# A change to a kernel

A Trainium2 kernel in raw Bass. Each change is traced through the code before it is run; then its result is given, and at the end why.

## The inputs

From the reference program:

~~~python
D_MODEL = 1024
BATCH = 1
SEQ = 256
DEPTH = 2
CONV_WIDTH = D_MODEL // 2
CONV_GROUPS = 8
CONV_KERNEL = 31
N_HEADS = 8
HEAD_DIM = 64
N_KV_HEADS = 2
GQA = N_HEADS // N_KV_HEADS
ATTN_WIDTH = N_HEADS * HEAD_DIM
KV_WIDTH = N_KV_HEADS * HEAD_DIM
MIX_WIDTH = CONV_WIDTH + ATTN_WIDTH
N_BRANCH = 3
IN_WIDTH = 2 * CONV_WIDTH + ATTN_WIDTH + 6 * KV_WIDTH + N_HEADS * N_BRANCH
CMP_BLOCK = 32
CMP_STRIDE = 16
CMP_HIDDEN = 256
SEL_BLOCK = 64
SEL_TOPK = 8
WINDOW = 512
Q_BLOCK = 128
FORCE_BONUS = 1e4
NEG_INF = -1e30
D_FF = 2816
N_EXPERTS = 8
TOP_K = 2
D_FF_EXPERT = 3584
N_DENSE = (DEPTH + 1) // 2
N_MOE = DEPTH // 2
EPS = 1e-6
kernel_name = "hymba_conformer_nsa_moe_block"
_drawn_inputs = setup_inputs
def setup_inputs(seed: int = 0) -> dict:
    key = jax.random.key(seed)
    ks = jax.random.split(key, 32)
    def nrm(k, shape, scale):
        return jax.random.normal(k, shape, jnp.float32) * scale
    L, Dh = DEPTH, HEAD_DIM
    return {
        "x": nrm(ks[0], (BATCH, SEQ, D_MODEL), 1.0),
        "attn_norm_g": 1.0 + nrm(ks[1], (L, D_MODEL), 0.02),
        "w_in": nrm(ks[2], (L, D_MODEL, IN_WIDTH), D_MODEL ** -0.5),
        "conv_dw_w": nrm(ks[3], (L, CONV_KERNEL, CONV_WIDTH), CONV_KERNEL ** -0.5),
        "conv_dw_b": nrm(ks[4], (L, CONV_WIDTH), 0.02),
        "conv_ln_g": 1.0 + nrm(ks[5], (L, CONV_WIDTH), 0.02),
        "conv_ln_b": nrm(ks[6], (L, CONV_WIDTH), 0.02),
        "q_norm_g": 1.0 + nrm(ks[7], (L, Dh), 0.02),
        "k_norm_g": 1.0 + nrm(ks[8], (L, N_BRANCH, Dh), 0.02),
        "cmp_pos_k": nrm(ks[9], (L, CMP_BLOCK, Dh), 0.1),
        "cmp_pos_v": nrm(ks[10], (L, CMP_BLOCK, Dh), 0.1),
        "cmp_k_w1": nrm(ks[11], (L, CMP_BLOCK * Dh, CMP_HIDDEN), (CMP_BLOCK * Dh) ** -0.5),
        "cmp_k_b1": nrm(ks[12], (L, CMP_HIDDEN), 0.02),
        "cmp_k_w2": nrm(ks[13], (L, CMP_HIDDEN, Dh), CMP_HIDDEN ** -0.5),
        "cmp_k_b2": nrm(ks[14], (L, Dh), 0.02),
        "cmp_v_w1": nrm(ks[15], (L, CMP_BLOCK * Dh, CMP_HIDDEN), (CMP_BLOCK * Dh) ** -0.5),
        "cmp_v_b1": nrm(ks[16], (L, CMP_HIDDEN), 0.02),
        "cmp_v_w2": nrm(ks[17], (L, CMP_HIDDEN, Dh), CMP_HIDDEN ** -0.5),
        "cmp_v_b2": nrm(ks[18], (L, Dh), 0.02),
        "w_out": nrm(ks[19], (L, MIX_WIDTH, D_MODEL), MIX_WIDTH ** -0.5),
        "ffn_norm_g": 1.0 + nrm(ks[20], (L, D_MODEL), 0.02),
        "dense_w1": nrm(ks[21], (N_DENSE, D_MODEL, D_FF), D_MODEL ** -0.5),
        "dense_w3": nrm(ks[22], (N_DENSE, D_MODEL, D_FF), D_MODEL ** -0.5),
        "dense_w2": nrm(ks[23], (N_DENSE, D_FF, D_MODEL), D_FF ** -0.5),
        "router_w": nrm(ks[24], (N_MOE, D_MODEL, N_EXPERTS), D_MODEL ** -0.5),
        "moe_w1": nrm(ks[25], (N_MOE, N_EXPERTS, D_MODEL, D_FF_EXPERT), D_MODEL ** -0.5),
        "moe_w3": nrm(ks[26], (N_MOE, N_EXPERTS, D_MODEL, D_FF_EXPERT), D_MODEL ** -0.5),
        "moe_w2": nrm(ks[27], (N_MOE, N_EXPERTS, D_FF_EXPERT, D_MODEL), D_FF_EXPERT ** -0.5),
    }
def setup_inputs(seed=0):
    import zlib
    import numpy as np
    out = dict(_drawn_inputs(seed))
    spreads = {}
    factors = {'q_norm_g': 2.689,
     'k_norm_g': 4.149,
     'cmp_pos_k': 3.113,
     'cmp_k_b1': 8.0,
     'cmp_k_b2': 6.557,
     'cmp_v_b1': 2.822,
     'cmp_v_b2': 3.737}
    for name, (base, spread) in spreads.items():
        noise = np.random.default_rng([zlib.crc32(name.encode()), seed]).standard_normal(out[name].shape)
        drawn = base * np.exp(spread * noise) if base else spread * noise
        out[name] = __import__('jax').numpy.asarray(drawn.astype(out[name].dtype))
    for name, factor in factors.items():
        out[name] = (out[name] * factor).astype(out[name].dtype)
    return out
~~~

## The kernel

This version passes the check below. Parts that the changes do not touch are left out, as marked.

~~~python
from contextlib import ExitStack
import concourse.bass as bass
from concourse import mybir
P = 128
BANK = 512
ALU = mybir.AluOpType
ACT = mybir.ActivationFunctionType
F32 = mybir.dt.float32
F32R = mybir.dt.float32r
I32 = mybir.dt.int32
AX_X = mybir.AxisListType.X
NEG = -1e30
EPS = 1e-6
def hymba_trunk(nc, x, w_in, cmp_k_w1, cmp_v_w1, w_out, dense_w1, dense_w3, dense_w2,
                moe_w1, moe_w3, moe_w2, small, rows, router, out):
    S, D = x.shape
    L = w_in.shape[0]
    CONV = w_out.shape[1] // 2
    HD, KV, G = 64, 2, 4
# ... lines 20 to 22 left out
    NCMP = (S - CMP_BLOCK) // CMP_STRIDE + 1
    CPAD = 32
    MC = CPAD + NCMP
    HID = cmp_k_w1.shape[2]
    FD = dense_w1.shape[1]
    E, FE = moe_w1.shape[0], moe_w1.shape[2]
    NT = S // P
    KD = D // P
    NH = D // BANK
# ... lines 32 to 37 left out
    FCH = FE // BANK
    FB = BANK // P
# ... lines 40 to 42 left out
    col, at = {}, 0
# ... lines 44 to 48 left out
    SLOTS, SLOT, PIECE, RAW, SPLIT = 4, 8 * BANK, 4 * BANK, 7, 3
    DG = 2 * P
    NDG = FD // DG
# ... lines 52 to 63 left out
    slot_of = {key: n for n, key in enumerate(slots)}
    halved = [key for key in slots if key[0] == "win" and key[2] < 2]
    turn_of = {key: len([o for o in slots[:n + 1] if o not in halved and slot_of[o] % SLOTS == n % SLOTS])
               for n, key in enumerate(slots)}
# ... lines 68 to 75 stand in the diff
    MIXED = (((0, 0, P, 0),), ((1, 0, HALF, 0), (2, 0, HALF, HALF)))
    PAIRED = (((0, 0, HALF, 0), (1, 0, HALF, HALF)),)
    WHOLE = (((0, 0, P, 0),), ((0, P, P, 0),))
# ... lines 79 to 97 stand in the diff
        if lead == 0:
            return order
        own = [key for key in order if key[3] == 0 and key[0] != "e2"]
        got, ahead, met = own[:2 * lead], own[2 * lead:], 0
        for key in order:
# ... lines 103 to 111 left out
    FETCH = [fetches(lanes, LEAD if t == 0 else 0) for t, lanes in enumerate(LANES)]
    FETCH_AGAIN = fetches(WHOLE, 0)
    PART = [{key: m for m, key in enumerate(order)} for order in FETCH]
    PART_AGAIN = {key: m for m, key in enumerate(FETCH_AGAIN)}
    def tally(each_turn, again):
        at = [0]
        for n in each_turn:
            at.append(at[-1] + n)
        return at, again
    PARTS = tally([len(order) for order in FETCH], len(FETCH_AGAIN))
    USES = tally([len(uses(lanes)) for lanes in LANES], len(uses(WHOLE)))
# ... lines 123 to 130 stand in the diff
        for t, lanes in enumerate(LANES):
            last = last_uses(lanes)
            for what in FETCH[t]:
# ... lines 134 to 142 left out
    PLACE, FILLED = places()
    ctx = ExitStack()
    with ctx:
        def sb(name, shape, dt=F32):
            return ctx.enter_context(nc.sbuf_tensor(name, shape, dt))
        def sem(name):
            return ctx.enter_context(nc.semaphore(name))
        ring = sb("ring", [P, SLOTS * SLOT])
        SHIFT = 16
        assert SHIFT * 4 == 64
        scratch_phase = ExitStack()
        scratch = scratch_phase.enter_context(nc.sbuf_tensor("scratch", [P, 2 * SPLIT * PIECE + 2 * SHIFT], F32))
# ... lines 155 to 162 left out
        ident = sb("ident", [P, P])
        before = sb("before", [P, P])
# ... lines 165 to 188 left out
        wgt_tab = sb("wgt_tab", [P, NT, 2 * E])
# ... lines 190 to 202 left out
        def carve(sizes):
            at, got = 0, []
# ... lines 205 to 221 left out
        def spare(part, n, end):
            at = taken[part]
# ... lines 224 to 241 left out
        hn_flat = hn[:].rearrange("p i d -> p (i d)")
# ... lines 243 to 252 left out
        def sb_d(name, shape, dt=F32):
            return dense_phase.enter_context(nc.sbuf_tensor(name, shape, dt))
        hT_hi, hT_lo = sb_d("hT_hi", [P, KD, S], F32R), sb_d("hT_lo", [P, KD, S], F32R)
        dact_hi, dact_lo = sb_d("dact_hi", [P, 2, 2, S], F32R), sb_d("dact_lo", [P, 2, 2, S], F32R)
        dsg, dact = sb_d("dsg", [P, 2, 2 * S]), sb_d("dact", [P, 2, 2 * S])
        dense_phase.close()
# ... lines 259 to 265 stand in the diff
        slot_weight = sb_e("slot_weight", [P, 2])
        key, rank, room, extra = sb_e("key", [P, E]), sb_e("rank", [P, E]), sb_e("room", [P, E]), sb_e("extra", [P, E])
        above, perm = sb_e("above", [P, E, E]), sb_e("perm", [P, E, E])
        moved = sb_e("moved", [P, NT, E, E])
# ... lines 270 to 277 stand in the diff
        glu_arrived = [sem(f"glu{h}_arrived") for h in range(2)]
        slot_arrived = [sem(f"slot{s}_arrived") for s in range(SLOTS)]
        piece_arrived = [sem(f"piece{s}_arrived") for s in range(RAW)]
        part_arrived = [sem(f"part{s}_arrived") for s in range(RING)]
# ... lines 282 to 305 left out
        o_psum, mix_ready = sem("o_psum"), sem("mix_ready")
# ... lines 307 to 311 left out
        w_hi_ready, w_lo_ready, w_used = sem("w_hi_ready"), sem("w_lo_ready"), sem("w_used")
# ... lines 313 to 315 left out
        dve_step, act_step = sem("dve_step"), sem("act_step")
        logit_psum, lse_ready, lexp_ready, chosen_ready, pos_psum, trips_ready, eidx_ready, tie_ready = (
            sem("logit_psum"), sem("lse_ready"), sem("lexp_ready"), sem("chosen_ready"), sem("pos_psum"),
            sem("trips_ready"), sem("eidx_ready"), sem("tie_ready"))
        order_ready, iota_ready = sem("order_ready"), sem("iota_ready")
        hback_psum, h_ready = sem("hback_psum"), sem("h_ready")
        sg_ready, act_ready = sem("sg_ready"), sem("act_ready")
# ... lines 323 to 330 stand in the diff
        def place(t):
            return (t + 2) % RAW
        def raw(t):
            return ring[:, place(t) * PIECE:(place(t) + 1) * PIECE]
# ... lines 335 to 350 left out
        def split_part(low, t):
            at = (low * SPLIT + t % SPLIT) * PIECE + SHIFT
# ... lines 353 to 355 left out
        def last_read(key):
            kind, l, c = key
            if kind[0] == "d":
                return w_lo_ready, piece_of[key] + 1
            return {"win": (glu_psum, CC * (l + 1)) if c < 2 else (z_psum, 6 * l + Z_COUNT[c - 2][1]),
                    "cmp": (hid_psum, l + 1),
                    "wout": (wo_psum, 2 * NT * l + NH * (NT - 1) + c + 1)}[kind]
        def wait_slot(eng, kind, l, c):
            n = slot_of[kind, l, c]
            eng.wait_ge(slot_arrived[n % SLOTS], 16 * turn_of[kind, l, c])
# ... lines 366 to 389 stand in the diff
            return slice(n * P + tile[3], n * P + tile[3] + tile[2])
        units = [(0, 0, 0, 4), (0, 1, 0, 4), (1, 0, 0, 2), (1, 0, 2, 2), (1, 1, 0, 2), (1, 1, 2, 2)]
# ... lines 392 to 398 left out
        GLU_BANK = (0, 6, 7, 5)
        Z_COUNT, Z_BANK = ((5, 6), (1, 2), (3, 4)), ((0, 5), (2, 1), (4, 3))
        MEAN_BANK, VAR_BANK, DEV_BANK = (0, 1), (4, 6), (3, 1)
        ZDUP_BANK, HID_BANK, KC_BANK, CS_BANK = (6, 7), 2, 6, 7
        Q_BANK, K_BANK, CPT_BANK, O_BANK = (4, 0), (1, 3), (4, 6), (3, 0)
        Q_TURN, K_TURN, CONV_COUNT = (2, 4), (1, 3), (94, 124)
        S_BANK = ((7, 5), (4, 2), (1, 3), (6, 5), (2, 0), (1, 7))
        PT_BANK = ((0, 7), (4, 5), (4, 6), (5, 6), (5, 6), (0, 7))
# ... lines 407 to 414 stand in the diff
        def _(sp):
            for i in range(NT):
                sp.dma_start(x_sb[:, i, :], x[i * P:(i + 1) * P, :]).then_inc(x_loaded[i], 16)
            tenant = {}
            for key in stream:
                if key in slot_of:
                    n = slot_of[key]
                    parts, dst, arrived = (2 * (n % SLOTS), 2 * (n % SLOTS) + 1), slot(n), slot_arrived[n % SLOTS]
                else:
                    t = piece_of[key]
                    parts, dst, arrived = (place(t),), raw(t), piece_arrived[t % RAW]
                for before_it in dict.fromkeys(tenant[q] for q in parts if q in tenant):
                    sp.wait_ge(*last_read(before_it))
                tenant.update({q: key for q in parts})
                src, k, m = source(*key)
                dst = dst[:, 0:k * m].rearrange("p (k n) -> p k n", k=k)
                if key in halved:
                    sp.dma_start(dst[:, :, 0:S], src[:, :, 0:S]).then_inc(glu_arrived[0], 16)
                    if key[2] == 1:
                        for c in range(2):
                            sp.dma_start(view("win", key[1], c)[:, :, S:BANK],
                                         source("win", key[1], c)[0][:, :, S:BANK]).then_inc(glu_arrived[1], 16)
                else:
                    sp.dma_start(dst, src).then_inc(arrived, 16)
# ... lines 439 to 452 stand in the diff
                for m, (kind, c, half, who) in enumerate(FETCH[t], PARTS[0][t]):
                    s, _, after = PLACE[m]
                    if after is not None:
# ... lines 456 to 463 stand in the diff
                        else:
                            sp.wait_ge(order_ready, 1)
                            r = RANKS[t][who]
                            w[who] = weights(sp.value_load(order_i[0:1, r:r + 1], min_val=0, max_val=E - 1))
                    fetch(w[who], s, kind, c, half)
            sp.wait_ge(trips_ready, 1)
            more = sp.value_load(trips_i[0:1, 0:1], min_val=0, max_val=1)
            with sp.If(more > 0):
                freed = [last_uses(WHOLE)[key] for key in FETCH_AGAIN]
                sp.wait_ge(w_used, BASE + USES[0][TURNS])
# ... lines 474 to 484 stand in the diff
                sp.wait_ge(added, FOUR[0][TURNS - 1] + q + 1)
                sp.dma_start(out[i * P:(i + 1) * P, n * BANK:(n + 1) * BANK],
                             x_sb[:, i, n * BANK:(n + 1) * BANK]).then_inc(stored, 16)
            sp.wait_ge(stored, 16 * NT * NH)
        @block.gpsimd
        def _(pl):
            nc.gpsimd.memset(ident[:], 0.0).then_inc(const_step, 1)
# ... lines 492 to 507 left out
            nc.gpsimd.memset(tie[:, 0:1], float(16 * S * E)).then_inc(tie_ready, 1)
# ... lines 509 to 526 left out
            for l in range(L):
# ... lines 528 to 532 left out
                def squares(h):
                    pl.wait_ge(centred_ready, 2 * l + h + 1)
                    part = slice(2 * h, 2 * h + 2)
# ... lines 536 to 582 left out
        def _(sc):
# ... lines 584 to 608 left out
            for l in range(L):
# ... lines 610 to 785 left out
                if l == 0:
                    for g in range(NDG + 1):
                        if g >= 1:
                            sc.wait_ge(dact_ready, g)
                            if g >= 3:
                                sc.wait_ge(w_used, piece_of["d2", 0, g - 3] + 1)
# ... lines 792 to 794 left out
                        if g < NDG:
                            sc.wait_ge(w_used, piece_of["d1", 0, g] + 1)
                            if g >= 2:
                                sc.wait_ge(dact_ready, g - 1)
                            nc.scalar.activation(dsg[:, g % 2, :], bank[4 + g % 2][:], ACT.Silu).then_inc(dsg_ready, 1)
# ... lines 800 to 802 left out
            for q in range(4):
                i, h = divmod(q, 2)
                sc.wait_ge(hback_psum, q + 1)
                nc.scalar.copy(h_rows[:, i, h * BANK:(h + 1) * BANK], bank[HBACK_BANK[q]][:]).then_inc(h_ready, 1)
            sc.wait_ge(lse_ready, 1)
            nc.scalar.activation(rv[:, 3, :], rv[:, 2, :], ACT.Exp).then_inc(lexp_ready, 1)
            nc.scalar.activation(cstat[:, 1:2], ones[:, 0:1], ACT.Silu)
            def gathered(j, lanes, q):
                sc.wait_ge(xs_psum, nth(j, FOUR, q + 1))
                width = len(lanes) * P
# ... lines 813 to 851 stand in the diff
                turn(t, LANES[t], LANES[t + 1] if t + 1 < TURNS else None)
            sc.wait_ge(trips_ready, 1)
# ... lines 854 to 861 left out
        def _(dv):
# ... lines 863 to 872 left out
            def mean_square(m, i):
                dv.wait_ge(ss_ready, NH * (NT * m + i + 1))
                V.tensor_scalar(ss[:, i:i + 1], half_ms[:, i, 0:1], half_ms[:, i, 1:2], EPS, ALU.add,
                                ALU.add).then_inc(ms_ready, 1)
# ... lines 877 to 907 left out
            def add_to_x(b, i, n):
                part = x_sb[:, i, n * BANK:(n + 1) * BANK]
# ... lines 910 to 1265 left out
            def select_again(j):
                dv.wait_ge(own_psum, nth(j, OWN, 0))
# ... lines 1268 to 1287 left out
                                        op1=ALU.subtract))
            link(V.tensor_reduce(mcount[:, 0:1], order_f[:], AX_X, ALU.max))
            link(V.tensor_scalar(mcount[:, 0:1], mcount[:, 0:1], 0.0, None, ALU.is_gt))
# ... lines 1291 to 1329 stand in the diff
            pe.wait_ge(const_ready, 7)
            def keep_busy(b, n):
                for _ in range(n):
# ... lines 1333 to 1346 left out
            for l in range(L):
# ... lines 1348 to 1355 left out
                def z_product(c, i):
# ... lines 1357 to 1359 left out
                    dst = bank[Z_BANK[c][i]][:, 0:w.shape[2]]
# ... lines 1361 to 1371 left out
                def glu_product(c):
# ... lines 1373 to 1376 left out
                    if c in glu_hi:
                        for half in range(2):
                            pe.wait_ge(glu_lo_ready, 4 * l + 2 * (c - 1) + half + 1)
                            dst, hi, lo = bank[GLU_BANK[c]][:, half * S:(half + 1) * S], glu_hi[c][:, half], glu_lo[c][:, half]
# ... lines 1381 to 1670 left out
                if l == 0:
                    keep_busy(3, 20)
                    pe.wait_ge(hTs_ready, 3)
                    def up(kind, g):
                        t = piece_of[kind, 0, g]
                        pe.wait_ge(w_lo_ready, t + 1)
                        if g >= 2:
                            pe.wait_ge(dact_ready, g - 1)
                        hi, lo = split_views(t, KD)
                        for f in range(2):
                            dst = bank[(4 if kind == "d1" else 6) + g % 2][:, f * S:(f + 1) * S]
                            c = slice(f * P, (f + 1) * P)
                            for k in range(KD):
                                if k == KD // 2:
                                    pe.wait_ge(hTs_ready, 4)
                                T.matmul(dst, hi[:, k, c], hT_hi[:, k, :], start=(k == 0), stop=False)
                                T.matmul(dst, hi[:, k, c], hT_lo[:, k, :], start=False, stop=False)
                                last = T.matmul(dst, lo[:, k, c], hT_hi[:, k, :], start=False, stop=(k == KD - 1))
                        last.then_inc(w_used, 1)
                    def down(g):
                        t = piece_of["d2", 0, g]
                        pe.wait_ge(w_lo_ready, t + 1)
                        pe.wait_ge(dact_lo_ready, g + 1)
                        hi, lo = split_views(t, 2)
                        order = [(f, n, i) for f in range(2) for n in range(NH) for i in range(NT)]
                        if g == NDG - 1:
                            order.sort(key=lambda o: o[2])
                        for f, n, i in order:
                            first, end = g == 0 and f == 0, g == NDG - 1 and f == 1
                            c = slice(n * BANK, (n + 1) * BANK)
                            dst, r = bank[2 * n + i][:], slice(i * P, (i + 1) * P)
                            T.matmul(dst, dact_hi[:, g % 2, f, r], hi[:, f, c], start=first, stop=False)
                            T.matmul(dst, dact_hi[:, g % 2, f, r], lo[:, f, c], start=False, stop=False)
                            last = T.matmul(dst, dact_lo[:, g % 2, f, r], hi[:, f, c], start=False, stop=end)
                            if end and (n, i) == (NH - 1, 0):
                                last.then_inc(dense_done, 1)
                        last.then_inc(w_used, 1)
# ... lines 1708 to 1720 left out
            def gather(lanes, q):
                width = len(lanes) * P
                for k in range(2):
                    kk = 2 * q + k
                    for i in range(NT):
                        last = T.matmul(bank[XS_BANK[q]][:, k * S:k * S + width], h_rows[:, i, kk * P:(kk + 1) * P],
                                        sel[:, i, 0:width], start=(i == 0), stop=(i == NT - 1))
# ... lines 1728 to 1858 stand in the diff
    from concourse import mybir as mb
    from concourse.bass_utils import run_bass_kernel_spmd
    a = {name: np.asarray(v) for name, v in inputs.items()}
    B, S, D = a["x"].shape
    L, P = a["w_in"].shape[0], 128
    HD, KV, G = 64, 2, 4
    def cols(v):
# ... lines 1866 to 1882 left out
    half = wo.shape[1] // 2
# ... lines 1884 to 1899 left out
~~~

## The check

Each version is built for the chip and then run in the instruction-level simulator with its race detector on. The run must end, and the outputs must be finite and agree with the reference within bounds. A version can fail by a data race, a semaphore race, a deadlock, NaN or inf, wrong values, a read of memory that it has not written, or a refusal by the build. The simulator fills memory that was never written with NaN and refuses most reads of bytes that still belong to an earlier tile.

## Change 1, to the kernel above

~~~diff
--- before.py
+++ after.py
@@ -68,8 +68,12 @@
     piece_of = {key: n for n, key in enumerate(pieces)}
     BASE = len(pieces)
     assert E == 8 and BASE % SPLIT == 0
-    RING = 14
-    FIRST_PARTS = (4, 5, 6, 7, 8, 9, 10, 11, 12, 13, 0, 1, 2, 3)
+    RING, EXTRA, RING_AGAIN = 16, 2, 14
+    FIRST_PARTS = (4, 5, 6, 7, 8, 9, 10, 11, 12, 13, 0, 1, 2, 3, 14, 15)
+    SUBS = (2, 2, 2, 1)
+    BLOCKS = len(SUBS)
+    CHUNK = tuple(sum(SUBS[:c]) for c in range(BLOCKS))
+    assert sum(SUBS) == FCH
     HALF, QUARTER = P // 2, P // 4
     SHARED = tuple(((2, n * QUARTER, QUARTER, 0), (n, HALF, QUARTER, QUARTER), (n, 0, QUARTER, HALF),
                     (n, QUARTER, QUARTER, HALF + QUARTER)) for n in range(2))
@@ -79,19 +83,26 @@
     RANKS = ((0, 2, 3), (1, 4, 5), (6, 7))
     LANES = (SHARED, MIXED, PAIRED)
     TURNS = len(LANES)
-    LEAD = 4
+    LEAD = 5
     def readers(lane):
         return tuple(dict.fromkeys(tile[0] for tile in lane))
     def uses(lanes):
         order = []
-        for c in range(FCH + 1):
-            if c < FCH:
-                order += [("e1", c, half, x, n) for n in range(len(lanes)) for half in range(2) for x in readers(lanes[n])]
+        def up(kind, c, n):
+            order.extend((kind, c, part, x, n) for part in range(2 * SUBS[c]) for x in readers(lanes[n]))
+        def down(c, n):
+            order.extend(("e2", c, part, x, n) for part in range(2 * SUBS[c]) for x in readers(lanes[n]))
+        for c in range(BLOCKS):
             for n in range(len(lanes)):
-                if c < FCH:
-                    order += [("e3", c, half, x, n) for half in range(2) for x in readers(lanes[n])]
-                if c >= 1:
-                    order += [("e2", c - 1, half, x, n) for half in range(2) for x in readers(lanes[n])]
+                up("e1", c, n)
+                if c >= 1 and n == len(lanes) - 1 and n > 0:
+                    down(c - 1, 0)
+            for n in range(len(lanes)):
+                up("e3", c, n)
+                if c >= 1 and n == len(lanes) - 1:
+                    down(c - 1, n)
+        for n in range(len(lanes)):
+            down(BLOCKS - 1, n)
         return order
     def fetches(lanes, lead):
         order = list(dict.fromkeys(key[:4] for key in uses(lanes)))
@@ -123,8 +134,8 @@
     STEPS = tally([FCH * len(lanes) for lanes in LANES], FCH * len(WHOLE))
     OWN, FOUR = tally([len(lanes) for lanes in LANES], len(WHOLE)), tally([4] * TURNS, 4)
     COPIED = tally([2 * len(lanes) for lanes in LANES], 2 * len(WHOLE))
+    SUMS = tally([2 * BLOCKS * len(lanes) for lanes in LANES], 2 * BLOCKS * len(WHOLE))
     SELECTS = tally([NT * sum(len(readers(lane)) for lane in lanes) for lanes in LANES], NT * len(WHOLE))
-    assert PARTS[1] % RING == 0
     def places():
         free, got, filled = list(FIRST_PARTS), [], [0] * RING
         until = {}
@@ -259,7 +270,9 @@
         def sb_e(name, shape, dt=F32):
             return expert_phase.enter_context(nc.sbuf_tensor(name, shape, dt))
         h_rows = sb_e("h_rows", [P, NT, D])
-        actT = sb_e("actT", [P, 2, BANK])
+        actT = sb_e("actT", [P, 2, 2 * BANK])
+        act = sb_e("act", [P, 2, 2 * BANK])
+        ring_more = sb_e("ring_more", [P, EXTRA * PIECE])
         ye = sb_e("ye", [P, 2, D])
         sel = sb_e("sel", [P, NT, 2 * P])
         selT = sb_e("selT", [P, 2, S])
@@ -270,8 +283,7 @@
         order_f, order_i = sb_e("order_f", [P, E]), sb_e("order_i", [P, E], I32)
         iota_x = sb_e("iota_x", [P, QUARTER + HALF])
         xs = hT
-        sg = hn_flat[:, 0:2 * BANK].rearrange("p (a n) -> p a n", a=2)
-        act = hn_flat[:, 2 * BANK:4 * BANK].rearrange("p (a n) -> p a n", a=2)
+        sg = hn_flat[:, 0:4 * BANK].rearrange("p (a n) -> p a n", a=2)
         expert_phase.close()
         bank = [ctx.enter_context(nc.psum_tensor(f"bank{b}", [P, BANK], F32)) for b in range(8)]
         x_loaded, par_loaded = [sem(f"x{i}_loaded") for i in range(NT)], sem("par_loaded")
@@ -323,8 +335,7 @@
         actT_psum, actT_ready = sem("actT_psum"), sem("actT_ready")
         sel_ready, own_psum, own_ready = sem("sel_ready"), sem("own_psum"), sem("own_ready")
         xs_psum, xs_ready = sem("xs_psum"), sem("xs_ready")
-        ye_left_ready, ye_right_ready, back_psum, added = (
-            sem("ye_left_ready"), sem("ye_right_ready"), sem("back_psum"), sem("added"))
+        down_psum, summed, back_psum, added = sem("down_psum"), sem("summed"), sem("back_psum"), sem("added")
         dense_done, stored = sem("dense_done"), sem("stored")
         def slot(n):
             return ring[:, (n % SLOTS) * SLOT:(n % SLOTS + 1) * SLOT]
@@ -366,24 +377,37 @@
         def wait_raw(eng, t):
             eng.wait_ge(piece_arrived[t % RAW], 16 * (t // RAW + 1))
         def part(s):
-            home, at = (ring, s) if s < 2 * SLOTS else (scratch, s - 2 * SLOTS)
+            if s < 2 * SLOTS:
+                home, at = ring, s
+            elif s < 2 * SLOTS + 2 * SPLIT:
+                home, at = scratch, s - 2 * SLOTS
+            else:
+                home, at = ring_more, s - 2 * SLOTS - 2 * SPLIT
             return home[:, at * PIECE:(at + 1) * PIECE]
         def nth(j, counts, n):
             at, again = counts
             return at[j] + n if isinstance(j, int) else j * again + (at[TURNS] + n)
         def used(j, lanes, key):
             return nth(j, USES, BASE + uses(lanes).index(key) + 1)
-        def step(lanes, c, n):
-            return c * len(lanes) + n
+        def step(lanes, c, n, sub=0):
+            return CHUNK[c] * len(lanes) + n * SUBS[c] + sub
+        def sums(lanes, c, n):
+            return 2 * (c * len(lanes) + n)
+        def up_pair(lanes, kind, c, n):
+            return UP_PAIR[((2 * c + (kind == "e3")) * len(lanes) + n) % 3]
+        def turn_bank(lanes, c, n, sub):
+            return DOWN_BANK[sub if c < BLOCKS - 1 else n]
+        def last_part(c):
+            return 2 * SUBS[c] - 1
         def part_place(j, key):
-            return PLACE[PARTS[0][j] + PART[j][key]][0] if isinstance(j, int) else PART_AGAIN[key] % RING
+            return PLACE[PARTS[0][j] + PART[j][key]][0] if isinstance(j, int) else PART_AGAIN[key] % RING_AGAIN
         def wait_part(eng, j, key):
             if isinstance(j, int):
                 s, turn, _ = PLACE[PARTS[0][j] + PART[j][key]]
                 eng.wait_ge(part_arrived[s], 16 * turn)
             else:
-                turn, s = divmod(PART_AGAIN[key], RING)
-                eng.wait_ge(part_arrived[s], j * (16 * (PARTS[1] // RING)) + 16 * (FILLED[s] + turn + 1))
+                turn, s = divmod(PART_AGAIN[key], RING_AGAIN)
+                eng.wait_ge(part_arrived[s], j * (16 * (PARTS[1] // RING_AGAIN)) + 16 * (FILLED[s] + turn + 1))
         def rows_of(tile):
             return slice(tile[3], tile[3] + tile[2])
         def slots_of(n, tile):
@@ -407,8 +431,7 @@
         WO_BANK = ((4, 3), (2, 5))
         TR_BANK = ((4, 5, 6, 7), (0, 6, 7, 1))
         LN0 = 24
-        UP_BANK, T_BANK, Y_BANK, XS_BANK = (0, 1, 2), 3, ((4, 5), (6, 7)), (1, 2, 0, 1)
-        BACK_BANK, LAST_BACK_BANK = (4, 5, 6, 7), (6, 7, 0, 1)
+        UP_PAIR, DOWN_BANK, XS_BANK, BACK_BANK = ((0, 1), (2, 3), (4, 5)), (6, 7), (2, 3, 4, 5), (6, 7, 4, 5)
         HBACK_BANK, POS_BANK, COUNT0 = (3, 4, 6, 5), 1, 32
         block = ctx.enter_context(nc.Block())
         @block.sync
@@ -439,14 +462,16 @@
             def weights(e):
                 return (moe_w1[e].rearrange("(k p) n -> p k n", p=P), moe_w3[e].rearrange("(k p) n -> p k n", p=P),
                         moe_w2[e].rearrange("(k p) n -> p k n", p=P))
-            def fetch(w, s, kind, c, half):
+            def fetch(w, s, kind, c, at):
                 w1, w3, w2 = w
                 if kind == "e2":
-                    src = w2[:, c * FB + 2 * half:c * FB + 2 * half + 2, :]
+                    f = CHUNK[c] * FB + 2 * at
+                    src = w2[:, f:f + 2, :]
                     dst = part(s).rearrange("p (k n) -> p k n", k=2)
                 else:
-                    src = (w1 if kind == "e1" else w3)[:, 4 * half:4 * half + 4, c * BANK:(c + 1) * BANK]
-                    dst = part(s).rearrange("p (k n) -> p k n", k=4)
+                    k, n = 4 // SUBS[c], SUBS[c] * BANK
+                    src = (w1 if kind == "e1" else w3)[:, k * at:k * at + k, CHUNK[c] * BANK:CHUNK[c] * BANK + n]
+                    dst = part(s).rearrange("p (k n) -> p k n", k=k)
                 sp.dma_start(dst, src).then_inc(part_arrived[s], 16)
             for t in range(TURNS):
                 w = {}
@@ -456,8 +481,10 @@
                         sp.wait_ge(w_used, BASE + after)
                     elif s in tenant:
                         sp.wait_ge(*last_read(tenant[s]))
+                    elif s < 2 * SLOTS + 2 * SPLIT:
+                        sp.wait_ge(o_psum, NT * L)
                     else:
-                        sp.wait_ge(o_psum, NT * L)
+                        sp.wait_ge(*last_read(("wout", L - 1, NH - 1)))
                     if who not in w:
                         if RANKS[t][who] == 0:
                             w[who] = weights(0)
@@ -474,11 +501,11 @@
                 with sp.Fori(0, E) as j:
                     w = weights(j)
                     for m, (kind, c, half, _) in enumerate(FETCH_AGAIN):
-                        if m >= RING:
-                            sp.wait_ge(w_used, nth(j, USES, BASE + freed[m - RING]))
+                        if m >= RING_AGAIN:
+                            sp.wait_ge(w_used, nth(j, USES, BASE + freed[m - RING_AGAIN]))
                         else:
-                            sp.wait_ge(w_used, nth(j, USES, BASE + freed[m - RING] - USES[1]))
-                        fetch(w, m % RING, kind, c, half)
+                            sp.wait_ge(w_used, nth(j, USES, BASE + freed[m - RING_AGAIN] - USES[1]))
+                        fetch(w, m % RING_AGAIN, kind, c, half)
                 sp.wait_ge(added, FOUR[0][TURNS] + E * FOUR[1])
             for q in range(NT * NH):
                 n, i = divmod(q, NT)
@@ -813,39 +840,38 @@
                 nc.scalar.copy(xs[:, 2 * q:2 * q + 2, 0:width],
                                bank[XS_BANK[q]][:].rearrange("p (k s) -> p k s", k=2)[:, :, 0:width]).then_inc(xs_ready, 1)
             def silu(j, lanes, c, n):
-                sc.wait_ge(w_used, used(j, lanes, ("e1", c, 1, readers(lanes[n])[-1], n)))
+                sc.wait_ge(w_used, used(j, lanes, ("e1", c, last_part(c), readers(lanes[n])[-1], n)))
                 if c >= 1:
-                    sc.wait_ge(act_ready, nth(j, STEPS, step(lanes, c - 1, n) + 1))
-                b = UP_BANK[(2 * c * len(lanes) + n) % 3]
-                nc.scalar.activation(sg[:, n, :], bank[b][:], ACT.Silu).then_inc(sg_ready, 1)
+                    sc.wait_ge(act_ready, nth(j, STEPS, step(lanes, c - 1, n, SUBS[c - 1] - 1) + 1))
+                for sub in range(SUBS[c]):
+                    nc.scalar.activation(sg[:, n, sub * BANK:(sub + 1) * BANK], bank[up_pair(lanes, "e1", c, n)[sub]][:],
+                                         ACT.Silu).then_inc(sg_ready, 1)
             def turned(j, lanes, c, n):
-                sc.wait_ge(actT_psum, nth(j, STEPS, step(lanes, c, n) + 1))
-                nc.scalar.copy(actT[:, n, :], bank[T_BANK][:]).then_inc(actT_ready, 1)
+                for sub in range(SUBS[c]):
+                    sc.wait_ge(actT_psum, nth(j, STEPS, step(lanes, c, n, sub) + 1))
+                    b = turn_bank(lanes, c, n, sub)
+                    nc.scalar.copy(actT[:, n, sub * BANK:(sub + 1) * BANK], bank[b][:]).then_inc(actT_ready, 1)
             def own_slots(j, n):
                 sc.wait_ge(own_psum, nth(j, OWN, n + 1))
-                nc.scalar.copy(selT[:, n, :], bank[T_BANK][:, 0:S]).then_inc(own_ready, 1)
-                nc.scalar.copy(slot_weight[:, n:n + 1], bank[T_BANK][:, S:S + 1]).then_inc(own_ready, 1)
-            def left_half(j, lanes, n):
-                sc.wait_ge(w_used, used(j, lanes, ("e2", FCH - 1, 1, readers(lanes[n])[-1], n)))
-                nc.scalar.activation(ye[:, n, 0:BANK], bank[Y_BANK[n][0]][:], ACT.Copy,
-                                     scale=slot_weight[:, n:n + 1]).then_inc(ye_left_ready, 1)
+                nc.scalar.copy(selT[:, n, :], bank[DOWN_BANK[n]][:, 0:S]).then_inc(own_ready, 1)
+                nc.scalar.copy(slot_weight[:, n:n + 1], bank[DOWN_BANK[n]][:, S:S + 1]).then_inc(own_ready, 1)
             def turn(j, lanes, following=None):
-                for c in range(FCH):
-                    for n in range(len(lanes)):
+                for c in range(BLOCKS):
+                    silu(j, lanes, c, 0)
+                    if c >= 1:
+                        turned(j, lanes, c - 1, 0)
+                    for n in range(1, len(lanes)):
                         silu(j, lanes, c, n)
                         if c >= 1:
                             turned(j, lanes, c - 1, n)
-                    if 2 <= c < 2 + len(lanes):
-                        own_slots(j, c - 2)
+                    if c == 0:
+                        for n in range(len(lanes)):
+                            own_slots(j, n)
                 if following is not None:
-                    gathered(j + 1, following, 0)
-                    gathered(j + 1, following, 1)
+                    for q in range(4):
+                        gathered(j + 1, following, q)
                 for n in range(len(lanes)):
-                    turned(j, lanes, FCH - 1, n)
-                    if following is not None:
-                        gathered(j + 1, following, 2 + n)
-                for n in range(len(lanes)):
-                    left_half(j, lanes, n)
+                    turned(j, lanes, BLOCKS - 1, n)
             for q in range(4):
                 gathered(0, LANES[0], q)
             for t in range(TURNS):
@@ -1291,39 +1317,53 @@
             V.tensor_copy(trips_i[:], mcount[:, 0:1]).then_inc(trips_ready, 1)
             dv.wait_ge(trips_ready, 1)
             def gated(j, lanes, c, n):
-                dv.wait_ge(sg_ready, nth(j, STEPS, step(lanes, c, n) + 1))
-                dv.wait_ge(w_used, used(j, lanes, ("e3", c, 1, readers(lanes[n])[-1], n)))
-                b = UP_BANK[((2 * c + 1) * len(lanes) + n) % 3]
-                V.tensor_tensor(act[:, n, :], sg[:, n, :], bank[b][:], ALU.mult).then_inc(act_ready, 1)
-            def right_half(j, lanes, n):
-                dv.wait_ge(own_ready, nth(j, COPIED, 2 * (n + 1)))
-                dv.wait_ge(w_used, used(j, lanes, ("e2", FCH - 1, 1, readers(lanes[n])[-1], n)))
-                V.tensor_scalar(ye[:, n, BANK:], bank[Y_BANK[n][1]][:], slot_weight[:, n:n + 1], None,
-                                ALU.mult).then_inc(ye_right_ready, 1)
-            def add_back(j, banks):
-                for q, b in enumerate(banks):
+                dv.wait_ge(w_used, used(j, lanes, ("e3", c, last_part(c), readers(lanes[n])[-1], n)))
+                for sub in range(SUBS[c]):
+                    dv.wait_ge(sg_ready, nth(j, STEPS, step(lanes, c, n, sub) + 1))
+                    cols = slice(sub * BANK, (sub + 1) * BANK)
+                    V.tensor_tensor(act[:, n, cols], sg[:, n, cols], bank[up_pair(lanes, "e3", c, n)[sub]][:],
+                                    ALU.mult).then_inc(act_ready, 1)
+            def summing(j, lanes, c, n):
+                dv.wait_ge(w_used, used(j, lanes, ("e2", c, last_part(c), readers(lanes[n])[-1], n)))
+                if c == 0:
+                    dv.wait_ge(own_ready, nth(j, COPIED, 2 * (n + 1)))
+                for h in range(NH):
+                    cols = slice(h * BANK, (h + 1) * BANK)
+                    if c == 0:
+                        V.tensor_scalar(ye[:, n, cols], bank[DOWN_BANK[h]][:], slot_weight[:, n:n + 1], None,
+                                        ALU.mult).then_inc(summed, 1)
+                    else:
+                        dv.wait_ge(summed, nth(j, SUMS, sums(lanes, c - 1, n) + h + 1))
+                        V.scalar_tensor_tensor(out=ye[:, n, cols], in0=bank[DOWN_BANK[h]][:], scalar=slot_weight[:, n:n + 1],
+                                               in1=ye[:, n, cols], op0=ALU.mult, op1=ALU.add).then_inc(summed, 1)
+            def add_back(j):
+                for q, b in enumerate(BACK_BANK):
                     n, i = divmod(q, NT)
                     dv.wait_ge(back_psum, nth(j, FOUR, q + 1))
                     add_to_x(b, i, n).then_inc(added, 1)
             def turn(j, lanes, following=None):
-                for c in range(FCH):
+                for c in range(BLOCKS):
                     if c == 0 and isinstance(j, int) and j > 0:
-                        add_back(j - 1, BACK_BANK)
+                        add_back(j - 1)
+                    if c >= 1 and len(lanes) > 1:
+                        summing(j, lanes, c - 1, 0)
                     for n in range(len(lanes)):
                         gated(j, lanes, c, n)
-                    if c == 4 and following is not None:
+                    if c >= 1:
+                        summing(j, lanes, c - 1, len(lanes) - 1)
+                    if c == 1 and following is not None:
                         select(following)
                 for n in range(len(lanes)):
-                    right_half(j, lanes, n)
+                    summing(j, lanes, BLOCKS - 1, n)
             for t in range(TURNS):
                 turn(t, LANES[t], t + 1 if t + 1 < TURNS else None)
-            add_back(TURNS - 1, LAST_BACK_BANK)
+            add_back(TURNS - 1)
             more = dv.value_load(trips_i[0:1, 0:1], min_val=0, max_val=1)
             with dv.If(more > 0):
                 with dv.Fori(0, E) as j:
                     select_again(j)
                     turn(j, WHOLE)
-                    add_back(j, BACK_BANK)
+                    add_back(j)
         @block.tensor
         def _(pe):
             T = nc.tensor
@@ -1728,131 +1768,136 @@
                 last.then_inc(xs_psum, 1)
             def piece(j, key):
                 return part(part_place(j, key)).rearrange("p (k n) -> p k n", k=2 if key[0] == "e2" else 4)
-            def arrived(j, lanes, n, kind, c, half):
+            def arrived(j, lanes, n, kind, c, at):
                 w = {}
                 for x in readers(lanes[n]):
                     if x not in [y for lane in lanes[:n] for y in readers(lane)]:
-                        wait_part(pe, j, (kind, c, half, x))
-                    w[x] = piece(j, (kind, c, half, x))
+                        wait_part(pe, j, (kind, c, at, x))
+                    k = 2 if kind == "e2" else 4 // SUBS[c]
+                    w[x] = part(part_place(j, (kind, c, at, x))).rearrange("p (k n) -> p k n", k=k)
                 return w
             def last_tiles(lane):
                 return [max(t for t, tile in enumerate(lane) if tile[0] == x) for x in readers(lane)]
             def up(j, lanes, kind, c, n):
                 number = (2 * c + (kind == "e3")) * len(lanes) + n
-                b = UP_BANK[number % 3]
                 if number >= 3:
                     (c0, third), n0 = divmod((number - 3) // len(lanes), 2), (number - 3) % len(lanes)
-                    pe.wait_ge(act_ready if third else sg_ready, nth(j, STEPS, step(lanes, c0, n0) + 1))
-                for half in range(2):
+                    pe.wait_ge(act_ready if third else sg_ready, nth(j, STEPS, step(lanes, c0, n0, SUBS[c0] - 1) + 1))
+                subs, ks = SUBS[c], 4 // SUBS[c]
+                for at in range(2 * subs):
                     if number == 0:
-                        pe.wait_ge(xs_ready, nth(j, FOUR, 3 + half))
-                    w = arrived(j, lanes, n, kind, c, half)
-                    for k in range(4):
-                        kk = 4 * half + k
-                        for t, tile in enumerate(lanes[n]):
-                            mm = T.matmul(bank[b][rows_of(tile), :], xs[:, kk, slots_of(n, tile)], w[tile[0]][:, k, :],
-                                          start=(kk == 0), stop=(kk == KD - 1))
-                            if k == 3 and t in last_tiles(lanes[n]):
-                                mm.then_inc(w_used, 1)
+                        pe.wait_ge(xs_ready, nth(j, FOUR, 3 if ks * at < KD // 2 else 4))
+                    w = arrived(j, lanes, n, kind, c, at)
+                    for k in range(ks):
+                        kk = ks * at + k
+                        for sub in range(subs):
+                            dst = bank[up_pair(lanes, kind, c, n)[sub]]
+                            for t, tile in enumerate(lanes[n]):
+                                mm = T.matmul(dst[rows_of(tile), :], xs[:, kk, slots_of(n, tile)],
+                                              w[tile[0]][:, k, sub * BANK:(sub + 1) * BANK],
+                                              start=(kk == 0), stop=(kk == KD - 1))
+                                if k == ks - 1 and sub == subs - 1 and t in last_tiles(lanes[n]):
+                                    mm.then_inc(w_used, 1)
             def transposes(j, lanes, c, n):
-                pe.wait_ge(act_ready, nth(j, STEPS, step(lanes, c, n) + 1))
-                if step(lanes, c, n) > 0:
-                    pe.wait_ge(actT_ready, nth(j, STEPS, step(lanes, c, n)))
-                if n == 0 and 2 <= c < 2 + len(lanes):
-                    pe.wait_ge(own_ready, nth(j, COPIED, 2 * (c - 1)))
-                for k in range(FB):
-                    last = T.transpose(bank[T_BANK][:, k * P:(k + 1) * P], act[:, n, k * P:(k + 1) * P], ident[:])
-                last.then_inc(actT_psum, 1)
+                if c == 0 and n == 0:
+                    pe.wait_ge(own_ready, nth(j, COPIED, 2 * len(lanes)))
+                elif c < BLOCKS - 1 or n == 0:
+                    before_it = sums(lanes, c, n)
+                    pe.wait_ge(summed, nth(j, SUMS, before_it))
+                for sub in range(SUBS[c]):
+                    pe.wait_ge(act_ready, nth(j, STEPS, step(lanes, c, n, sub) + 1))
+                    for k in range(FB):
+                        f = slice((sub * FB + k) * P, (sub * FB + k + 1) * P)
+                        last = T.transpose(bank[turn_bank(lanes, c, n, sub)][:, k * P:(k + 1) * P], act[:, n, f], ident[:])
+                    last.then_inc(actT_psum, 1)
             def down(j, lanes, c, n):
-                pe.wait_ge(actT_ready, nth(j, STEPS, step(lanes, c, n) + 1))
-                if c == 0 and n == 0 and not (isinstance(j, int) and j == 0):
-                    pe.wait_ge(added, nth(j, FOUR, 0))
-                for half in range(2):
-                    w = arrived(j, lanes, n, "e2", c, half)
+                pe.wait_ge(actT_ready, nth(j, STEPS, step(lanes, c, n if c < BLOCKS - 1 else len(lanes) - 1, SUBS[c] - 1) + 1))
+                if c == BLOCKS - 1 and n > 0:
+                    pe.wait_ge(summed, nth(j, SUMS, sums(lanes, c, n)))
+                parts = 2 * SUBS[c]
+                for at in range(parts):
+                    w = arrived(j, lanes, n, "e2", c, at)
                     for k in range(2):
-                        f0 = (2 * half + k) * P
-                        start, end = c == 0 and half == 0 and k == 0, c == FCH - 1 and half == 1 and k == 1
+                        f0 = (2 * at + k) * P
+                        start, end = at == 0 and k == 0, at == parts - 1 and k == 1
                         for h in range(NH):
                             for t, tile in enumerate(lanes[n]):
-                                mm = T.matmul(bank[Y_BANK[n][h]][rows_of(tile), :],
+                                mm = T.matmul(bank[DOWN_BANK[h]][rows_of(tile), :],
                                               actT[:, n, f0 + tile[3]:f0 + tile[3] + tile[2]],
                                               w[tile[0]][:, k, h * BANK:(h + 1) * BANK], start=start, stop=end)
                                 if k == 1 and h == NH - 1 and t in last_tiles(lanes[n]):
                                     mm.then_inc(w_used, 1)
             def own_slots(j, lanes, n, columns):
-                pe.wait_ge(actT_ready, nth(j, STEPS, step(lanes, 1, len(lanes) - 1) + 1 + n * len(lanes)))
+                b = DOWN_BANK[n]
+                pe.wait_ge(trips_ready, 1)
                 for i in range(NT):
-                    T.transpose(bank[T_BANK][:, i * P:(i + 1) * P], sel[:, i, n * P:(n + 1) * P], ident[:])
+                    T.transpose(bank[b][:, i * P:(i + 1) * P], sel[:, i, n * P:(n + 1) * P], ident[:])
                 for i in range(NT):
                     for tile in lanes[n]:
-                        last = T.matmul(bank[T_BANK][rows_of(tile), S:S + 1], sel[:, i, slots_of(n, tile)],
+                        last = T.matmul(bank[b][rows_of(tile), S:S + 1], sel[:, i, slots_of(n, tile)],
                                         wgt_tab[:, i, bass.ds(columns[tile[0]], 1)], start=(i == 0), stop=(i == NT - 1))
                 last.then_inc(own_psum, 1)
-            def scatter(j, lanes, banks):
-                pe.wait_ge(ye_left_ready, nth(j, OWN, len(lanes)))
-                if banks is not LAST_BACK_BANK:
-                    pe.wait_ge(ye_right_ready, nth(j, OWN, len(lanes)))
-                for q, b in enumerate(banks):
+            def scatter(j, lanes):
+                pe.wait_ge(summed, nth(j, SUMS, 2 * BLOCKS * len(lanes)))
+                for q, b in enumerate(BACK_BANK):
                     h, i = divmod(q, NT)
-                    if q == NT and banks is LAST_BACK_BANK:
-                        pe.wait_ge(ye_right_ready, nth(j, OWN, len(lanes)))
                     for n in range(len(lanes)):
                         last = T.matmul(bank[b][:], selT[:, n, i * P:(i + 1) * P], ye[:, n, h * BANK:(h + 1) * BANK],
                                         start=(n == 0), stop=(n == len(lanes) - 1))
                     last.then_inc(back_psum, 1)
             def turn(j, lanes, columns, previous=None, following=None):
-                for c in range(FCH):
-                    for n in range(len(lanes)):
-                        up(j, lanes, "e1", c, n)
+                for c in range(BLOCKS):
+                    up(j, lanes, "e1", c, 0)
+                    if c == 0 and previous is not None:
+                        scatter(j - 1, previous)
+                    if c >= 1:
+                        transposes(j, lanes, c - 1, 0)
+                    if len(lanes) > 1:
+                        up(j, lanes, "e1", c, 1)
                         if c >= 1:
-                            transposes(j, lanes, c - 1, n)
-                    if c == 0 and previous is not None:
-                        scatter(j - 1, previous, BACK_BANK)
-                    for n in range(len(lanes)):
-                        up(j, lanes, "e3", c, n)
-                        if c == FCH - 1 and n == len(lanes) - 1 and following is not None:
-                            pe.wait_ge(sel_ready, SELECTS[0][j + 2])
-                            pe.wait_ge(sg_ready, STEPS[0][j + 1])
-                            gather(following, 0)
-                            pe.wait_ge(act_ready, STEPS[0][j + 1] - 1)
-                            gather(following, 1)
+                            down(j, lanes, c - 1, 0)
+                    if c == 0 and not (isinstance(j, int) and j == 0):
+                        pe.wait_ge(added, nth(j, FOUR, 0))
+                    up(j, lanes, "e3", c, 0)
+                    if c == 0:
+                        own_slots(j, lanes, 0, columns)
+                    if len(lanes) > 1:
                         if c >= 1:
-                            down(j, lanes, c - 1, n)
-                        if n == 0 and 2 <= c < 2 + len(lanes):
-                            own_slots(j, lanes, c - 2, columns)
-                transposes(j, lanes, FCH - 1, 0)
+                            transposes(j, lanes, c - 1, 1)
+                        up(j, lanes, "e3", c, 1)
+                        if c == 0:
+                            own_slots(j, lanes, 1, columns)
+                    if c >= 1:
+                        down(j, lanes, c - 1, len(lanes) - 1)
                 if following is not None:
-                    pe.wait_ge(act_ready, STEPS[0][j + 1])
+                    pe.wait_ge(sel_ready, SELECTS[0][j + 2])
+                    pe.wait_ge(sg_ready, STEPS[0][j + 1])
+                    gather(following, 0)
+                    gather(following, 1)
+                    pe.wait_ge(act_ready, STEPS[0][j + 1] - 1)
                     gather(following, 2)
-                for n in range(1, len(lanes)):
-                    transposes(j, lanes, FCH - 1, n)
-                down(j, lanes, FCH - 1, 0)
-                if following is not None:
-                    pe.wait_ge(xs_ready, nth(j + 1, FOUR, 1))
                     gather(following, 3)
-                for n in range(1, len(lanes)):
-                    down(j, lanes, FCH - 1, n)
+                for n in range(len(lanes)):
+                    transposes(j, lanes, BLOCKS - 1, n)
+                for n in range(len(lanes)):
+                    down(j, lanes, BLOCKS - 1, n)
             keep_busy(2, 3)
             pe.wait_ge(sel_ready, SELECTS[0][1])
             pe.wait_ge(h_ready, 4)
             for q in range(4):
-                if q == 3:
-                    pe.wait_ge(xs_ready, 1)
                 gather(LANES[0], q)
             for t in range(TURNS):
                 turn(t, LANES[t], RANKS[t], LANES[t - 1] if t > 0 else None, LANES[t + 1] if t + 1 < TURNS else None)
-            scatter(TURNS - 1, LANES[TURNS - 1], LAST_BACK_BANK)
+            scatter(TURNS - 1, LANES[TURNS - 1])
             pe.wait_ge(trips_ready, 1)
             more = pe.value_load(trips_i[0:1, 0:1], min_val=0, max_val=1)
             with pe.If(more > 0):
                 with pe.Fori(0, E) as j:
                     pe.wait_ge(sel_ready, nth(j, SELECTS, SELECTS[1]))
                     for q in range(4):
-                        if q == 3:
-                            pe.wait_ge(xs_ready, nth(j, FOUR, 1))
                         gather(WHOLE, q)
                     turn(j, WHOLE, (j + E,))
-                    scatter(j, WHOLE, BACK_BANK)
+                    scatter(j, WHOLE)
 def kernel(**inputs):
     import numpy as np
     import concourse.bacc as bacc
~~~

### Trace

1. Diff, in order.
   - Constants: `RING` 14→16, `RING_AGAIN` 14, `SUBS=(2,2,2,1)`, `CHUNK=(0,2,4,6)`, `LEAD` 4→5.
   - `uses`: new order. `SUMS` added, the assert on `PARTS[1]` dropped.
   - SBUF: `actT` doubled, `act` gets its own tensor, `ring_more` is new, `sg` takes all of `hn_flat`.
   - Semaphores: `down_psum` and `summed` replace the two `ye_*` ones.
   - Helpers: `part`, `step`, `sums`, `up_pair`, `turn_bank`.
   - Banks: up pairs 0/1, 2/3, 4/5; down 6, 7; gather 2-5; scatter 6, 7, 4, 5.
   - Sync: `fetch` shapes, a first wait for parts 14 and 15, the repeat ring of 14.
   - ScalarE, VectorE and TensorE turns are rewritten.

2. Does `uses` match PE order? For two lanes at c=1, `uses` gives e1 n0, e1 n1, e2(0) n0, e3 n0, e3 n1, e2(0) n1. PE `turn` issues up e1 0, transposes, up e1 1, down(0,0), up e3 0, transposes, up e3 1, down(0,1): the same products. With one lane both give e1, e3, e2(c-1). Increments: `k == ks - 1 and sub == subs - 1 and t in last_tiles` gives one per reader and part. For SHARED lane 0 the readers are (2,0) and the last tiles 0 and 3, so the order agrees. `used` holds.

3. Shapes. For SUBS=2 a part is k=2 rows of 1024 columns = 2048 = `PIECE`; at=0..3 covers k=0..7. For the last block k=4, n=512, at=0..1. e2: `f = CHUNK[c]*FB + 2*at`; c=2, at=3 gives f=22,23, and c=3 gives 24..27 of 28. `actT` column (2·at+k)·128 reaches 896+128=1024, its new width. These agree.

4. Up banks. `number >= 3` waits for the reader of number-3. Two lanes, c=1, e3 n1: number 7, minus 3 = 4, e1 c1 n0, so `sg_ready`; both use pair 1. Number 15 (last) uses bank 0 and waits for number 12. The next turn's number 0 writes banks 0/1 after the transposes waited `act_ready` for every step. Numbers 1 and 2 need banks 2-5; number 0 has waited `xs_ready` 4 by at=2, so the gather copies are done. kk 0..3 need only gathers 0 and 1, and 3 is awaited.

5. Gathers of the following turn. Banks 2/3 were last used by number 13 (e1), closed by `sg_ready, STEPS[0][j + 1]`. Banks 4/5 were last used by number 14, the second-last gated product, closed by `STEPS[0][j + 1] - 1`. `xs` is overwritten only after `xs_psum`; the Trainium skill states that matmuls start and complete in program order, so the earlier reads of `xs` are over.

6. Banks 6/7. Scatter waits `summed` for the whole turn, and PE waits `added` before e3 c0, hence before own_slots. `transposes(0,0)` waits `own_ready` 2·len. `transposes(0,1)` waits sums(0,1)=2, both halves of lane 0. `down(0,0)` waits `actT_ready` 2 (both subs copied). At c=2, transposes(2,0) waits sums(2,0)=8, all of blocks 0 and 1. In the last block lane 0 turns in bank 6 and lane 1 in bank 7; `down(3,0)` waits for both copies, `down(3,1)` for lane 0's sums. No two engines meet in one bank.

7. Scatter banks 4/5 in the next turn: e1 n0 has waited all four `xs_ready`, and number 2 comes after `added`. In the repeat loop, gather to banks 4/5 follows `sel_ready`, which VectorE raises after its previous `add_back`. This also permits dropping the `xs_ready` waits, since all four gather banks differ.

8. SBUF reuse.
   - `act`: gated(c,n) waits on e3 c n, which PE issues after transposes(c-1,n).
   - `actT`: turned(c,n) waits on transposes(c,n), which follow down(c-1,n).
   - `sg`: silu waits for the last `act_ready` of the lane's previous block.
   - `ye`: block 0 overwrites after down(0,n), which follows the scatter.
   - `selT`, `slot_weight`: rewritten after `own_psum`, later in PE order than the scatter, which itself waited `summed`.
   - `sel`: select(following) comes after summing(0, last), which waited on every own copy.

9. VectorE read-after-write on `ye`: the skill's Vector page warns that the DRAIN does not protect it. `dv.wait_ge(summed, ... sums(lanes, c - 1, n) + h + 1)` covers it: c=1, n=0, h=0 waits 1, the instruction that wrote that half. `scalar_tensor_tensor` has one PSUM tensor, one SBUF tensor and an SBUF scalar, all starting at partition 0; legal.

10. Could the engines cycle in the turn? At c=1 ScalarE does silu(1,0), turned(0,0), silu(1,1), turned(0,1). VectorE does summing(0,0), gated(1,0), gated(1,1), summing(0,1). PE down(0,0) needs turned(0,0), which precedes silu(1,1); e3 c1 n0 needs act of (0,1), finished in block 0. At the tail ScalarE takes the four gathers before the last turned, as PE issues them. `own_slots` waits `trips_ready`, raised before VectorE's first turn. No cycle.

11. Repeat ring. Parts per trip are 42 = 3·14, so the dropped assert still holds for `RING_AGAIN`. Order: e1_0 0-3, e3_0 4-7, e1_1 8-11, e2_0 12-15, e3_1 16-19, e1_2 20-23, e2_1 24-27, e3_2 28-31, e1_3 32-33, e2_2 34-37, e3_3 38-39, e2_3 40-41. e2_1 part 26 needs part 12 (e2_0) freed by down(0,1), before e2_1's first use after e1_2. Part 38 needs 24, freed after e3_2. No deadlock.

12. Turn 0 ring with `LEAD` 5: can 16 parts be too few? Expert slot 2 is shared by both lanes, so its e2_0 (4 parts) and e3_1 (4) are both held when lane 1 starts e3_1, plus one of expert slot 1: 9. Seven remain for expert slot 0's lead. A lead kept constant at 10 would give 19 and hang; a lead that drains as keys are met fits. With a lead kept constant at 10 the first block alone needs 4+1+10=15. The deciding loop after `for key in order:` and the body of `places` are left out. The counter `met` beside the list `ahead` fits a draining lead, but does not prove one. This stays a risk.

13. Space: `actT` +4096, `act` +8192, `ring_more` +16384 = 28672 bytes per partition in a phase that overlays the layer and dense phases. The total cannot be formed from the printed lines.

14. `ring_more` is filled early. Its first write waits `last_read(("wout", L-1, NH-1))`: wo_psum 4+2+1+1 = 8, the last output product of layer 1. Dense tensors belong to layer 0 and are finished. Readers of layer tensors after that product are not visible. Parts 14 and 15 are not used in the repeat loop, and `FILLED` counts only indices below 14 there.

15. Weighing. The riskiest new access in the printed code is transposes, own copies and down products sharing banks 6/7; `pe.wait_ge(summed, nth(j, SUMS, before_it))` with the `own_ready` and `actT_ready` waits closes it. What remains is the unseen lead loop (a possible hang) and the unseen space total. No printed line establishes a fault, so the forecast is a pass with a reserve for a deadlock in turn 0's fetch order.

Verdict before the run: it passes the check (chance of passing: 66 in 100).

### Result

The version passed the check. It also gave the right result on a Trainium2 chip.

## Why change 1 passed

A near version failed with a data race:

~~~text
RaceCondition: Single-core race (core 0)
READ(wgt_tab) without proper synchronization with prior op WRITE(wgt_tab) which is DVE instruction #606, but this READ is only synchronized with DVE instructions through #597.
Prior Instruction I-4148 : DVE TensorReduce wait:S[dve_step]>=81 out=[dt.float32@wgt_tab_set:[[32, 128], [16, 2], [1, 8]]] in=[dt.float32@moved_set:[[128, 128], [8, 16], [1, 8]]] op=AluOpType.add axis=AxisListType.X  update:S[dve_step]++1
[cut]
~~~

From that version to this one:

~~~diff
--- before.py
+++ after.py
@@ -1830,4 +1830,5 @@
             def own_slots(j, lanes, n, columns):
                 b = DOWN_BANK[n]
+                pe.wait_ge(trips_ready, 1)
                 for i in range(NT):
                     T.transpose(bank[b][:, i * P:(i + 1) * P], sel[:, i, n * P:(n + 1) * P], ident[:])
~~~

The riskiest change moves `own_slots` forward. It reads `wgt_tab[:, i, bass.ds(columns[tile[0]], 1)]`, which VectorE writes. The old kernel ran it from block 2 on, behind `pe.wait_ge(actT_ready, ... step(lanes, 1, len(lanes) - 1) + 1 ...)`. That count rests on ScalarE copies of transposes that had waited for `act_ready`, and VectorE gates only after its routing work and its own `dv.wait_ge(trips_ready, 1)`.

Now it runs in block 0, after e3 of its lane. In turn 0 PE has not waited for any `act_ready` by then; the first such wait is in `transposes`, at c=1. Before it stand the first `sel_ready`, `h_ready`, `xs_ready`, the `part_arrived` waits and, for lane 1, one `sg_ready`. `pe.wait_ge(trips_ready, 1)` restores the missing edge, since VectorE raises it at the end of the routing work.

The near version lacks only that line. Its message names a read of `wgt_tab` synchronized through DVE #597, while the TensorReduce that writes it is #606. The printed part of the message does not name the reader, but the one added wait stands in `own_slots`, whose matmul reads `wgt_tab`, and with it the race is gone. The deciding rule comes from the message and, for the chip, from the Trainium skill: engines run in parallel and only a semaphore orders a write before another engine's read.

The trace in hindsight. The forecast was right, but the trace never tested `wgt_tab`. Step 10 cites "`own_slots` waits `trips_ready`" only to exclude a cycle, and step 15 calls the bank 6/7 sharing the riskiest access.

Step 5 is false in two places: "Banks 2/3 were last used by number 13" and "Banks 4/5 were last used by number 14". The last block has `SUBS` 1, so 13 and 14 use only banks 2 and 4; bank 3 was last used by number 10 and bank 5 by number 11. The waits cover both.

Step 12 rested on the left-out lead loop and `places`, steps 13 and 14 on left-out allocations and readers. The pass settles the turn 0 fetch order and that the build found space. Whether the repeat loop ran is not shown.

To carry over. When a cross-engine read is moved earlier in an engine's stream, list every tensor it reads, small tables included, and check that a wait already met at the new place covers each writer.
